# A change to a kernel

A Trainium2 kernel in Tile. Each change is traced through the code before it is run; then its result is given, and at the end why.

## The inputs

From the reference program:

~~~python
D_MODEL = 1024
BATCH = 1
SEQ = 2048
DEPTH = 1
GRID_W = 64
MEM_TOKENS = 256
MLSTM_HEADS = 4
MLSTM_QK_DIM = 64
MLSTM_V_DIM = 128
MLSTM_CHUNK = 64
MLSTM_CONV = 5
NA_HEADS = 8
NA_HEAD_DIM = 32
NA_WIN_ROWS = 8
NA_WIN_COLS = 16
MEM_HEADS = 4
MEM_HEAD_DIM = 64
N_BRANCH = 3
D_FF = 4 * D_MODEL
EPS = 1e-6
MLSTM_QK_W = MLSTM_HEADS * MLSTM_QK_DIM
MLSTM_V_W = MLSTM_HEADS * MLSTM_V_DIM
NA_W = NA_HEADS * NA_HEAD_DIM
MEM_W = MEM_HEADS * MEM_HEAD_DIM
IN_SPLITS = (2 * MLSTM_QK_W, MLSTM_V_W, MLSTM_V_W, 2 * MLSTM_HEADS, 2 * MLSTM_HEADS,
             3 * NA_W, MEM_W, N_BRANCH * D_MODEL)
D_IN = sum(IN_SPLITS)
kernel_name = 'hybrid_mlstm_natten_memxattn_block'
_drawn_inputs = setup_inputs
def setup_inputs(seed: int = 0) -> dict:
    key = jax.random.key(seed)
    ks = jax.random.split(key, 24)
    nrm = lambda k, shape, scale: jax.random.normal(k, shape, jnp.float32) * scale
    gain = lambda k, shape: 1.0 + 0.1 * jax.random.normal(k, shape, jnp.float32)
    L = DEPTH
    f_bias = (jnp.linspace(3.0, 6.0, MLSTM_HEADS, dtype=jnp.float32)[None, None, :]
              + nrm(ks[8], (L, 2, MLSTM_HEADS), 0.1))
    return {
        'x': nrm(ks[0], (BATCH, SEQ, D_MODEL), 1.0),
        'mem': nrm(ks[1], (BATCH, MEM_TOKENS, D_MODEL), 1.0),
        'g_mix': gain(ks[2], (L, D_MODEL)),
        'w_in': nrm(ks[3], (L, D_MODEL, D_IN), D_MODEL ** -0.5),
        'conv_w': nrm(ks[4], (L, MLSTM_CONV, 2 * MLSTM_QK_W), MLSTM_CONV ** -0.5),
        'conv_b': nrm(ks[5], (L, 2 * MLSTM_QK_W), 0.02),
        'b_igate': nrm(ks[6], (L, 2, MLSTM_HEADS), 0.1),
        'b_fgate': f_bias,
        'g_mlstm': gain(ks[7], (L, MLSTM_V_W)),
        'w_proj_mlstm': nrm(ks[9], (L, MLSTM_V_W, D_MODEL), MLSTM_V_W ** -0.5),
        'g_na_q': gain(ks[10], (L, NA_HEAD_DIM)),
        'g_na_k': gain(ks[11], (L, NA_HEAD_DIM)),
        'rpb': nrm(ks[12], (L, NA_HEADS, 2 * NA_WIN_ROWS - 1, 2 * NA_WIN_COLS - 1), 0.1),
        'w_proj_na': nrm(ks[13], (L, NA_W, D_MODEL), NA_W ** -0.5),
        'g_mem': gain(ks[14], (L, D_MODEL)),
        'w_mem_kv': nrm(ks[15], (L, D_MODEL, 2 * MEM_W), D_MODEL ** -0.5),
        'g_mem_q': gain(ks[16], (L, MEM_HEAD_DIM)),
        'g_mem_k': gain(ks[17], (L, MEM_HEAD_DIM)),
        'w_proj_mem': nrm(ks[18], (L, MEM_W, D_MODEL), MEM_W ** -0.5),
        'w_out': nrm(ks[19], (L, D_MODEL, D_MODEL), D_MODEL ** -0.5),
        'g_ffn': gain(ks[20], (L, D_MODEL)),
        'w_up': nrm(ks[21], (L, D_MODEL, D_FF), D_MODEL ** -0.5),
        'w_down': nrm(ks[22], (L, D_FF, D_MODEL), D_FF ** -0.5),
    }
def setup_inputs(seed=0):
    import zlib
    import numpy as np
    out = dict(_drawn_inputs(seed))
    spreads = {}
    factors = {'conv_b': 32.004,
     'b_igate': 64.0,
     'g_na_q': 6.629,
     'g_na_k': 6.582,
     'rpb': 28.737,
     'g_mem': 6.754,
     'g_mem_q': 8.0,
     'g_mem_k': 8.0,
     'g_mlstm': 7.255}
    for name, (base, spread) in spreads.items():
        noise = np.random.default_rng([zlib.crc32(name.encode()), seed]).standard_normal(out[name].shape)
        drawn = base * np.exp(spread * noise) if base else spread * noise
        out[name] = __import__('jax').numpy.asarray(drawn.astype(out[name].dtype))
    for name, factor in factors.items():
        out[name] = (out[name] * factor).astype(out[name].dtype)
    return out
~~~

## The kernel

This version passes the check below. Parts that the changes do not touch are left out, as marked.

~~~python
import numpy as np
import concourse.bass as bass
from concourse import mybir
F32 = mybir.dt.float32
F32R = mybir.dt.float32r
BF16 = mybir.dt.bfloat16
AF = mybir.ActivationFunctionType
ALU = mybir.AluOpType
AX = mybir.AxisListType
PSUM = bass.MemoryType.PSUM
DRAM = bass.MemoryType.DRAM
D = 1024
S = 2048
TB = 512
NB = S // TB
EPS = 1e-6
# ... lines 17 to 28 stand in the diff
    def ps(self, tag, shape=(128, 512)):
        self.n += 1
# ... lines 31 to 45 stand in the diff
        self.n += 1
        raw = self.p_w.tile([128, 2, 512], F32, name=f"wr_{self.n}", tag="wraw", bufs=2)
        nc.sync.dma_start(raw, src.rearrange("(k p) n -> p k n", p=128))
        w = self.p_w.tile([128, 2, 2, 512], F32R, name=f"ws_{self.n}", tag="wsp", bufs=6)
# ... lines 50 to 57 stand in the diff
        mm(out, lhs[0], rhs[1], start=False, stop=False)
        mm(out, lhs[1], rhs[0], start=False, stop=last)
    def run(self):
        tc = self.tc
        with tc.tile_pool(name="c", bufs=1) as self.p_c, \
             tc.tile_pool(name="dr", bufs=1, space=DRAM) as self.p_d, \
             tc.tile_pool(name="ps", bufs=1, space=PSUM) as self.p_ps_, \
             tc.tile_pool(name="w", bufs=1) as self.p_w, \
             tc.tile_pool(name="s2", bufs=14) as self.p_s2:
# ... lines 67 to 69 left out
            with tc.tile_pool(name="h", bufs=1) as self.p_h:
# ... lines 71 to 73 left out
                with tc.tile_pool(name="ml", bufs=1) as self.p_ml:
# ... lines 75 to 81 left out
    def debug(self):
        for k, ap in self.a.items():
            if k.startswith("dbg_"):
                src = self.scr[k[4:]]
                if isinstance(src, list):
# ... lines 87 to 90 left out
    def consts(self):
        nc, a = self.nc, self.a
        ct = lambda name, shape, dt=F32: self.p_c.tile(shape, dt, name=name)
        self.ident = ct("ident", [128, 128])
# ... lines 95 to 101 stand in the diff
    def scratch(self):
        d = lambda name, shape, dt=F32: self.p_d.tile(shape, dt, name=name)
        self.scr = dict(
            qk=d("s_qk", [128, 4, S]),
            v=[d(f"s_v{b}", [TB, 512]) for b in range(NB)],
            og=[d(f"s_o{b}", [TB, 512]) for b in range(NB)],
            gate=[d(f"s_g{b}", [24, 128, TB]) for b in range(NB)],
            qs=d("s_qs", [96, 8, 2, 8, 128]),
            ks=d("s_ks", [96, 8, S]),
            vna=d("s_vna", [S, 256]),
            hf=[d(f"s_hf{c}", [128, 512]) for c in range(S // 128)],
            hna=d("s_hna", [128, 2, 2, S]),
            hmem=d("s_hmem", [128, 2, 2, S]),
            x2=[d(f"s_x2{b}", [TB, D]) for b in range(NB)],
            ig=d("s_ig", [8, S]),
# ... lines 117 to 135 stand in the diff
        for t, src in enumerate(srcs):
            xt = src()
            ss = self.small(1)
# ... lines 139 to 142 left out
            nc.vector.scalar_tensor_tensor(xh, xt, r, gbc, ALU.mult, ALU.mult)
            for g in range(2):
                p = self.ps("tr", (128, 4, 128))
# ... lines 146 to 150 left out
                nc.scalar.activation(hi, p, AF.Copy)
                nc.vector.tensor_tensor(lo, p, hi.bitcast(F32), ALU.subtract)
# ... lines 153 to 159 left out
    def phase_1(self):
# ... lines 161 to 166 left out
        nc.scalar.activation(self.wif[:, 0], wif, AF.Copy)
        nc.vector.tensor_tensor(self.wif[:, 1], wif, self.wif[:, 0].bitcast(F32), ALU.subtract)
# ... lines 169 to 173 left out
        nc.vector.tensor_scalar(self.cw[:, 0:2], cw[:, 0:2], 1.0 / 16, None, ALU.mult)
        nc.vector.tensor_scalar(self.cw[:, 2:4], cw[:, 2:4], 0.5, None, ALU.mult)
# ... lines 176 to 180 left out
        nc.vector.tensor_scalar(self.gna[:, 0:1], gna[:, 0:1], 32 ** -0.5, None, ALU.mult)
        nc.vector.tensor_copy(self.gna[:, 1:2], gna[:, 1:2])
        self.mem_setup()
        for b in range(NB):
            self.block_a(b)
        self.drain()
    def wsrc(self, w, c0, rows=range(4)):
        return [w[q * 256:(q + 1) * 256, c0:c0 + 512] for q in rows]
    def lhs_tok(self, hT, k, t):
        sl = slice(t * 128, (t + 1) * 128)
        return hT[:, 0, k, sl], hT[:, 1, k, sl]
    def tok_group(self, lhsT, w, t):
        p = self.ps("mm")
        for k in range(8):
            wq, kk = w[k // 2], k % 2
            self.mm3(p, self.lhs_tok(lhsT, k, t), (wq[:, 0, kk], wq[:, 1, kk]), k == 0, k == 7)
        return p
    def ch_group(self, w, c, rhs, ks=range(8)):
        p = self.ps("mm")
        cs = slice(c * 128, (c + 1) * 128)
        for k in ks:
            wq, kk = w[k // 2], k % 2
            self.mm3(p, (wq[:, 0, kk, cs], wq[:, 1, kk, cs]), (rhs[:, 0, k], rhs[:, 1, k]), k == ks[0], k == ks[-1])
        return p
    def block_a(self, b):
# ... lines 206 to 220 stand in the diff
        s = self.s2([128, 512])
# ... lines 222 to 280 stand in the diff
        last = b == NB - 1
        n = TB + 2 if last else TB
        self.n += 1
        z = self.p_a.tile([128, TB + 6], F32, name=f"cz_{self.n}", tag="cz", bufs=2)
        nc.vector.tensor_copy(z[:, 0:4], self.halo[:, c])
        nc.scalar.activation(z[:, 4:4 + TB], p, AF.Copy)
# ... lines 287 to 291 left out
        nc.vector.tensor_scalar(y, z[:, 0:n], self.cw[:, c, 0:1], self.cw[:, c, 5:6], ALU.mult, ALU.add)
        for k in range(1, 5):
            nc.vector.scalar_tensor_tensor(y, z[:, k:k + n], self.cw[:, c, k:k + 1], y, ALU.mult, ALU.add)
        th = self.p_a.tile([128, TB + 2], F32, name=f"ct_{self.n}", tag="cy", bufs=3)[:, :n]
        nc.scalar.activation(th, y, AF.Tanh, scale=8.0 if c < 2 else 1.0)
        nc.vector.scalar_tensor_tensor(y, th, 1.0, y, ALU.add, ALU.mult)
        j0 = 2 if b == 0 else 0
        t0 = b * TB - 2
        nc.sync.dma_start(self.scr["qk"][:, c, t0 + j0:t0 + n], y[:, j0:n])
    def ml_consts(self):
        nc, p = self.nc, self.p_ml
        t = lambda name, shape, dt=F32: p.tile(shape, dt, name=name)
        self.mask = []
        for d in range(2):
# ... lines 306 to 310 left out
            self.mask.append(m)
# ... lines 312 to 319 left out
                                pattern=[[-1, 4], [0, 128]], channel_multiplier=1)
        self.ep = t("ep", [4, 2, 2, 64])
        nc.vector.memset(self.ep, 0.0)
        nc.gpsimd.affine_select(out=self.ep, in_=self.ep, compare_op=ALU.not_equal, fill=1.0, base=0,
                                pattern=[[-2, 2], [-1, 2], [0, 64]], channel_multiplier=1)
        self.rd = []
        for i in range(3):
            r = t(f"rd{i}", [36, 4, 128])
            nc.vector.memset(r, 0.0)
# ... lines 329 to 341 stand in the diff
        self.gml = t("gml", [128, 512])
# ... lines 343 to 349 stand in the diff
        nc = self.nc
        view = lambda ap: ap.rearrange("r (s t) -> (r s) t", t=128)
        f, e, u, l = [self.s2([128, 128]) for _ in range(4)]
        nc.sync.dma_start(f, view(self.scr["fg"]))
        nc.scalar.activation(e, f, AF.Abs)
        nc.scalar.activation(e, e, AF.Exp, scale=-1.0)
        nc.vector.tensor_scalar(u, e, 1.0, None, ALU.add)
        nc.scalar.activation(l, u, AF.Ln)
        nc.vector.scalar_tensor_tensor(u, u, -1.0, e, ALU.add, ALU.subtract)
        nc.scalar.activation(e, l, AF.Exp, scale=-1.0)
        nc.vector.tensor_tensor(u, u, e, ALU.mult)
        nc.vector.tensor_tensor(l, l, u, ALU.subtract)
        nc.vector.scalar_tensor_tensor(l, f, 0.0, l, ALU.min, ALU.subtract)
# ... lines 363 to 389 stand in the diff
        else:
# ... lines 391 to 419 stand in the diff
        first = c == (0 if d == 0 else 15)
        final = c == (15 if d == 0 else 0)
        tl = 127 if d == 0 else 0
# ... lines 423 to 429 stand in the diff
        self.nrd += 1
        nc.gpsimd.tensor_tensor(rd[0:4], self.bd, R["r"][:, cs].unsqueeze(1).to_broadcast([4, 4, 128]), ALU.mult)
        yield
        pd = self.ps("mx", (128, 4, 128))
        nc.tensor.matmul(pd, R["at"][:, cs], rd, start=True, stop=False)
        nc.tensor.matmul(pd, self.identb, self.mask[d], start=False, stop=True)
        de = self.s2([128, 4, 128])
        nc.scalar.activation(de, pd, AF.Exp)
        pt = self.s2([128, 4, 128])
        par = lambda x, i: x.rearrange("p (a b) t -> p a b t", b=2)[:, :, i]
        for i in range(2):
            psc = self.ps("mx", (128, 2, 128))
            hp = slice(i * 64, i * 64 + 64)
            for j in range(2):
                nc.tensor.matmul(psc[:, j], qk[hp, 2 + j], qk[hp, j], start=True, stop=True)
            nc.vector.tensor_tensor(par(pt, i), psc, par(de, i), ALU.mult)
        yield
        if not final:
# ... lines 448 to 458 stand in the diff
        for h in range(4):
            hp = slice((h % 2) * 64, (h % 2) * 64 + 64)
            o = pn[h % 2][:, h // 2]
            nc.tensor.matmul(o, pt[:, h], v1[:, h], start=True, stop=first)
            if not first:
                nc.tensor.matmul(o, qw[hp, h // 2], C[hp, h // 2], start=False, stop=True)
        if not final:
            pu = self.ps("mx", (128, 2, 129))
            for h in range(4):
                hp = slice((h % 2) * 64, (h % 2) * 64 + 64)
                nc.tensor.matmul(pu[hp, h // 2], kw[:, h], v1[:, h], start=True, stop=True)
            Cn = self.row("C%d" % d, (128, 2, 129))
            for j in range(2):
# ... lines 472 to 478 stand in the diff
        for j in range(2):
            nc.scalar.activation(den[:, j::2], pn[j][:, :, 128], AF.Abs)
        nc.vector.tensor_tensor(den, den, R["em"][:, cc], ALU.max)
        rec = self.small(4)
        nc.vector.reciprocal(rec, den)
        h = self.s2([128, 4, 128])
# ... lines 485 to 491 stand in the diff
        yield
        hf = self.s2([128, 4, 128])
        nc.sync.dma_start(hf, self.scr["hf"][c].rearrange("t (h e) -> t h e", h=4))
        og = self.s2([128, 512])
        nc.sync.dma_start(og, self.scr["og"][b][cs])
        nc.vector.tensor_tensor(h, h, hf, ALU.add)
        nc.gpsimd.tensor_tensor(hf, h, h, ALU.mult)
        ss = self.small(4)
        nc.vector.tensor_reduce(ss, hf, AX.X, ALU.add)
        rs = self.rstd(ss, 128)
        nc.vector.scalar_tensor_tensor(og, og, 1.0, self.gml, ALU.add, ALU.mult)
        nc.vector.tensor_tensor(h, h, rs.unsqueeze(2).to_broadcast([128, 4, 128]), ALU.mult)
        h2 = h.rearrange("p a b -> p (a b)")
        nc.vector.tensor_tensor(h2, h2, og, ALU.mult)
        yield
# ... lines 507 to 514 stand in the diff
        z = self.s2([128, 16, 32])
        nc.scalar.activation(z.rearrange("p a b -> p (a b)"), p, AF.Copy)
        sq = self.s2([128, 16, 32])
        nc.gpsimd.tensor_tensor(sq, z, z, ALU.mult)
        ss = self.small(16)
        nc.vector.tensor_reduce(ss, sq, AX.X, ALU.add)
        r = self.rstd(ss, 32)
        yield
        t0 = b * TB + t * 128
        for qk in range(2):
            for hg in range(2):
                i0 = qk * 8 + hg * 4
                zn = self.p_a.tile([128, 4, 3, 32], F32, name=f"zn{self.n}_{i0}_{t}_{b}", tag="zn", bufs=2)
                for h in range(4):
                    i = i0 + h
                    nc.vector.tensor_scalar(zn[:, h], z[:, i].unsqueeze(1).to_broadcast([128, 3, 32]), r[:, i:i + 1], None, ALU.mult)
                pt = self.ps("tr", (128, 4, 128))
                for h in range(4):
                    nc.tensor.transpose(pt[0:96, h], zn[:, h].rearrange("p a b -> p (a b)"), self.ident)
                st = self.s2([128, 512], F32R)
                g = self.gna[:, qk:qk + 1]
                lo = slice(64, 96) if qk == 0 else slice(32, 64)
                if qk == 0:
                    for half in range(2):
                        sv = st[:, half * 256:(half + 1) * 256].rearrange("p (a c) -> p a c", c=32)
                        pv = pt.rearrange("p h (r c) -> p (h r) c", c=64)[:, :, half * 32:half * 32 + 32]
                        nc.scalar.activation(sv[0:96], pv[0:96], AF.Copy, scale=g)
                        nc.vector.scalar_tensor_tensor(sv[lo], pv[lo], g[lo], sv[lo].bitcast(F32), ALU.mult, ALU.subtract)
                        dst = self.scr["qs"][:, 2 * b + t // 2, half, hg * 4:hg * 4 + 4, (t % 2) * 64:(t % 2) * 64 + 64]
                        nc.sync.dma_start(dst, sv[0:96].rearrange("p (h r) c -> p h (r c)", r=2).bitcast(F32))
                else:
                    sv = st.rearrange("p (h t) -> p h t", h=4)
                    nc.scalar.activation(sv[0:96], pt[0:96], AF.Copy, scale=g)
                    nc.vector.scalar_tensor_tensor(sv[lo], pt[lo], g[lo], sv[lo].bitcast(F32), ALU.mult, ALU.subtract)
                    nc.sync.dma_start(self.scr["ks"][:, hg * 4:hg * 4 + 4, t0:t0 + 128], sv[0:96].bitcast(F32))
            yield
    def na_group(self, g):
# ... lines 552 to 557 left out
        for hg in range(2):
# ... lines 559 to 564 left out
            for half in range(2):
# ... lines 566 to 578 left out
                for h in range(4):
                    psc = self.ps("mx")
# ... lines 581 to 583 left out
                    mx = self.small(1)
                    nc.vector.tensor_tensor_reduce(sb[:, :nk], psc[:, :nk], bias[:, h, :nk], -1.0, 3e38, ALU.add, ALU.min, mx)
                    sm = self.small(1)
                    nc.scalar.activation(sb[:, :nk], sb[:, :nk], AF.Exp, scale=-1.0, bias=mx, accum_out=sm)
                    rs = self.small(1)
                    nc.vector.reciprocal(rs, sm)
                    nc.vector.tensor_scalar(sb[:, :nk], sb[:, :nk], rs, None, ALU.mult)
# ... lines 591 to 594 left out
                    ptp = self.ps("tr", (128, 4, 128))
                    for j in range(nkt):
                        nc.tensor.transpose(ptp[0:120, j], sb[:, j * 120:(j + 1) * 120], self.ident)
                    pt = self.s2([120, 4, 128])
                    if h % 2 == 0:
                        nc.scalar.activation(pt[:, :nkt], ptp[0:120, :nkt], AF.Copy)
                    else:
                        nc.vector.tensor_copy(pt[:, :nkt], ptp[0:120, :nkt])
                    pts.append(pt)
                    yield
                po = self.ps("mx")[:, 0:128]
                for j, (r0, n) in enumerate(kts):
# ... lines 607 to 609 left out
                hv = ho.rearrange("p l (r c) -> p l r c", c=64)[:, :, :, half * 32:half * 32 + 32]
                pv = po.rearrange("p (r c) -> p r c", c=32)
                nc.scalar.activation(hv[:, 0], pv, AF.Copy)
                nc.vector.tensor_tensor(hv[:, 1], pv, hv[:, 0].bitcast(F32), ALU.subtract)
                yield
            nc.sync.dma_start(self.scr["hna"][:, :, hg, g * 256:(g + 1) * 256], ho.bitcast(F32))
    def mem_setup(self):
# ... lines 617 to 620 left out
        nc.vector.tensor_scalar(self.gmqk[:, 0:1], gq[:, 0:1], 0.125, None, ALU.mult)
        nc.vector.tensor_copy(self.gmqk[:, 1:2], gq[:, 1:2])
        self.mk1 = p_a.tile([128, 4, 256], F32R, name="mk1")
        self.mklo = p_a.tile([64, 4, 256], F32R, name="mklo")
        self.mv = p_a.tile([128, 2, 256], F32, name="mv")
# ... lines 626 to 632 stand in the diff
            nc.scalar.activation(z, p, AF.Copy)
            nc.vector.tensor_copy(self.mv[:, t], z[:, 256:512])
            pt = self.mem_norm(z[:, 0:256])
            hi = self.mk1[:, :, t * 128:(t + 1) * 128]
            nc.scalar.activation(hi, pt, AF.Copy, scale=self.gmqk[:, 1:2])
            nc.vector.scalar_tensor_tensor(self.mklo[:, :, t * 128:(t + 1) * 128], pt[0:64], self.gmqk[0:64, 1:2],
                                           hi[0:64].bitcast(F32), ALU.mult, ALU.subtract)
    def mem_norm(self, z):
        nc = self.nc
        z4 = z.rearrange("p (h e) -> p h e", h=4)
        sq = self.s2([128, 4, 64])
        nc.gpsimd.tensor_tensor(sq, z4, z4, ALU.mult)
        ss = self.small(4)
        nc.vector.tensor_reduce(ss, sq, AX.X, ALU.add)
        r = self.rstd(ss, 64)
        zn = self.s2([128, 4, 2, 64])
        for h in range(4):
            nc.vector.tensor_scalar(zn[:, h], z4[:, h].unsqueeze(1).to_broadcast([128, 2, 64]), r[:, h:h + 1], None, ALU.mult)
        pt = self.ps("tr", (128, 4, 128))
# ... lines 652 to 654 left out
    def mem_unit(self, b, t, z):
        nc = self.nc
        pt = self.mem_norm(z[:, 256:512])
        q = self.s2([128, 4, 128], F32R)
        g = self.gmqk[:, 0:1]
        nc.scalar.activation(q, pt, AF.Copy, scale=g)
        nc.vector.scalar_tensor_tensor(q[64:128], pt[64:128], g[64:128], q[64:128].bitcast(F32), ALU.mult, ALU.subtract)
        yield
        ptp = []
        for hp in range(2):
            psc = self.ps("mx", (128, 2, 256))
            for j in range(2):
                h = 2 * hp + j
                nc.tensor.matmul(psc[:, j], q[:, h], self.mk1[:, h], start=True, stop=False)
                nc.tensor.matmul(psc[:, j], q[0:64, h], self.mklo[:, h], start=False, stop=True)
            nm = self.small(2)
            nc.vector.tensor_reduce(nm, psc, AX.X, ALU.max, negate=True)
            sm = self.small(2)
            e = self.s2([128, 2, 256])
            for j in range(2):
                nc.scalar.activation(e[:, j], psc[:, j], AF.Exp, bias=nm[:, j:j + 1], accum_out=sm[:, j:j + 1])
            rs = self.small(2)
            nc.vector.reciprocal(rs, sm)
            for j in range(2):
                nc.vector.tensor_scalar(e[:, j], e[:, j], rs[:, j:j + 1], None, ALU.mult)
            tp = self.ps("tr", (128, 4, 128))
            for j in range(2):
                for kt in range(2):
                    nc.tensor.transpose(tp[:, 2 * j + kt], e[:, j, kt * 128:(kt + 1) * 128], self.ident)
            pT = self.s2([128, 4, 128])
            nc.scalar.activation(pT, tp, AF.Copy)
            ptp.append(pT)
            yield
        po = self.ps("mx", (128, 4, 128))
        for hp in range(2):
            for kt in range(2):
                for j in range(2):
                    h = 2 * hp + j
                    nc.tensor.matmul(po[j * 64:(j + 1) * 64, hp], self.mv[:, kt, h * 64:(h + 1) * 64], ptp[hp][:, 2 * j + kt],
                                     start=kt == 0, stop=kt == 1, tile_position=(0, j * 64))
        ho = self.s2([128, 2, 2, 128], F32R)
        nc.scalar.activation(ho[:, 0], po[:, 0:2], AF.Copy)
        nc.vector.tensor_tensor(ho[:, 1], po[:, 0:2], ho[:, 0].bitcast(F32), ALU.subtract)
        t0 = b * TB + t * 128
        nc.sync.dma_start(self.scr["hmem"][:, :, :, t0:t0 + 128], ho.bitcast(F32))
        yield
    def phase_3(self):
        for b in reversed(range(NB)):
            self.block_b1(b)
    def block_b1(self, b):
        nc, a = self.nc, self.a
        mix = self.p_b.tile([128, 2, 8, TB], F32R, name=f"mix{b}", tag="mix", bufs=2)
        ts = slice(b * TB, (b + 1) * TB)
        nc.sync.dma_start(mix[:, :, 0:4].bitcast(F32), self.scr["hm"][b])
        for l in range(2):
            nc.sync.dma_start(mix[:, l, 4:6].bitcast(F32), self.scr["hna"][:, l, :, ts])
            nc.sync.dma_start(mix[:, l, 6:8].bitcast(F32), self.scr["hmem"][:, l, :, ts])
# ... lines 712 to 720 stand in the diff
                for br in range(3):
                    g = self.s2([128, 512])
                    nc.sync.dma_start(g, self.scr["gate"][b][br * 8 + n])
                    p = self.ch_group(w, cc, mix, kr[br])
                    nc.vector.scalar_tensor_tensor(g, g, 1.0, p, ALU.add, ALU.mult)
                    if acc is None:
                        acc = g
                    else:
                        nc.vector.tensor_tensor(acc, acc, g, ALU.add)
                    self.pump(1)
# ... lines 731 to 737 stand in the diff
                nc.sync.dma_start(xr, a["x"][r0:r0 + 128, half * 512:half * 512 + 512])
                p = self.tok_group(yT, w, t)
                nc.vector.tensor_tensor(xr, xr, p, ALU.add)
                nc.sync.dma_start(self.scr["x2"][b][t * 128:(t + 1) * 128, half * 512:half * 512 + 512], xr)
                self.pump(1)
    def phase_4(self):
        nc, a = self.nc, self.a
        nc.sync.dma_start(self.gbc, a["g_ffn"])
        for b in reversed(range(NB)):
            acc = []
            def loader(t, b=b, acc=acc):
                def load():
                    x = self.p_m.tile([128, D], F32, name=f"acc{b}_{t}", tag="acc", bufs=8)
                    nc.sync.dma_start(x, self.scr["x2"][b][t * 128:(t + 1) * 128])
                    acc.append(x)
                    return x
                return load
            xT = self.p_m.tile([128, 2, 8, TB], F32R, name=f"x2T{b}", tag="x2T", bufs=1)
            self.norm_transpose([loader(t) for t in range(4)], xT)
# ... lines 757 to 764 stand in the diff
                        nc.scalar.activation(r, p, AF.Relu)
                        s = self.s2([128, 512])
                        nc.vector.scalar_tensor_tensor(s, p, 0.0, r, ALU.max, ALU.mult)
                        t_ = self.p_m.tile([128, 2, TB], F32R, name=f"aT{b}_{c}_{half}_{cc}", tag="aT", bufs=11)
                        nc.scalar.activation(t_[:, 0], s, AF.Copy)
# ... lines 770 to 777 stand in the diff
                        for k in range(8):
                            wq, kk = w[k // 2], k % 2
                            self.mm3(p, (aT[k][:, 0, ts], aT[k][:, 1, ts]), (wq[:, 0, kk], wq[:, 1, kk]), k == 0, k == 7)
                        x = acc[t][:, half * 512:half * 512 + 512]
                        nc.vector.tensor_tensor(x, x, p, ALU.add)
                        if c == 3:
                            r0 = b * TB + t * 128
                            nc.sync.dma_start(a["out"][r0:r0 + 128, half * 512:half * 512 + 512], x)
class PsPool:
    BUFS = dict(mm=2, tr=2, mx=4)
    def __init__(self, pool):
        self.pool = pool
    def tile(self, shape, dt, name, tag, padded_shape=None):
        n = int(np.prod(shape[1:]))
        t = self.pool.tile([128, 512], dt, name=name, tag=tag, bufs=self.BUFS[tag])
        t = t[:, :n]
        if len(shape) == 3:
            t = t.rearrange("p (a b) -> p a b", b=shape[2])
        return t
def _rpb_layout(rpb):
    h = rpb.shape[0]
# ... lines 799 to 801 left out
    for half in range(2):
        for c in range(32):
            qc = half * 32 + c
            cs = min(max(qc - 8, 0), 48)
            for kc in range(cs, cs + 16):
                for pat, rng in ((0, range(3, 11)), (1, range(15))):
                    for dr in rng:
                        idx[pat, half, c, dr, kc - 24 * half] = dr * 31 + (kc - qc + 15)
    out = padded[:, idx]
    return np.ascontiguousarray(out.transpose(1, 2, 3, 0, 4, 5)).reshape(2, 2, 32, h, 600)
def layout(inp):
# ... lines 813 to 823 left out
    return dict(
        x=g["x"], mem=g["mem"], g_mix=bc(g["g_mix"]), g_ffn=bc(g["g_ffn"]), g_mem=bc(g["g_mem"]),
        w_in=w, w_if=wif.reshape(8, 128, 100).transpose(1, 0, 2), b_if=bif,
# ... lines 827 to 830 left out
        w_proj_na=g["w_proj_na"], w_proj_mem=g["w_proj_mem"], w_out=g["w_out"],
        w_up=g["w_up"], w_down=g["w_down"])
# ... lines 833 to 847 left out
~~~

## The check

Each version is built for the chip and then run in the instruction-level simulator with its race detector on. The run must end, and the outputs must be finite and agree with the reference within bounds. A version can fail by a data race, a semaphore race, a deadlock, NaN or inf, wrong values, a read of memory that it has not written, or a refusal by the build. The simulator fills memory that was never written with NaN and refuses most reads of bytes that still belong to an earlier tile. Tile gives a tile its slot at its first write; tiles of one tag take their slots in the order in which the code first writes them, while other ready work may be reordered; a deadlock over slots is found when the kernel is built.

## Change 1, to the kernel above

~~~diff
--- before.py
+++ after.py
@@ -17,12 +17,18 @@
 NEG = -1e30
 FF = 4096
 ROWS, GW = 32, 64
+GATES_1 = {0: [], 1: [], 2: [2], 3: [3]}
+GATES_2 = [1, 0]
+SPILL = [0, 1]
+RATE = {0: 3, 1: 3, 2: 3, 3: 4}
+RATE_2 = 3
 PIECES = dict(qk=0, v=512, o=1024, naqk=1552, navm=2064, gate=2576)
 class Body:
     def __init__(self, tc, a):
         self.tc, self.nc, self.a = tc, tc.nc, a
         self.n = 0
-        self.todo = []
+        self.todo, self.soon = [], []
+        self.wplan, self.wnext = self.plan(), None
     def s2(self, shape, dt=F32, bufs=None):
         self.n += 1
         return self.p_s2.tile(shape, dt, name=f"s2_{self.n}", tag="s2", padded_shape=None)
@@ -31,15 +37,15 @@
         return self.p_ps.tile(list(shape), F32, name=f"{tag}_{self.n}", tag=tag, padded_shape=[128, 512] if len(shape) == 2 else None)
     def pump(self, k):
         for _ in range(k):
-            while self.todo:
-                g = self.todo[0]
+            while self.soon or self.todo:
+                q = self.soon or self.todo
                 try:
-                    next(g)
+                    next(q[0])
                     break
                 except StopIteration:
-                    self.todo.pop(0)
+                    q.pop(0)
     def drain(self):
-        while self.todo:
+        while self.soon or self.todo:
             self.pump(1)
     def wquarter(self, src):
         nc = self.nc
@@ -50,8 +56,33 @@
         nc.scalar.activation(w[:, 0], raw, AF.Copy)
         nc.vector.tensor_tensor(w[:, 1], raw, w[:, 0].bitcast(F32), ALU.subtract)
         return w
-    def wpiece(self, srcs):
-        return [self.wquarter(s) for s in srcs]
+    def plan(self):
+        a = self.a
+        win = a["w_in"]
+        out = [self.wsrc(a["w_mem_kv"], 0)]
+        gates = [self.wsrc(win, PIECES["gate"] + 512 * j) for j in range(6)]
+        for b in range(NB):
+            out += [self.wsrc(win, PIECES[n]) for n in ("naqk", "navm", "qk", "v", "o")]
+            for g in GATES_1[b]:
+                out += gates
+        for g in GATES_2:
+            out += gates
+        for b in range(NB):
+            for half in range(2):
+                cols = slice(half * 512, half * 512 + 512)
+                out.append([a["w_proj_mlstm"][0:256, cols], a["w_proj_mlstm"][256:512, cols],
+                            a["w_proj_na"][:, cols], a["w_proj_mem"][:, cols]])
+            out += [self.wsrc(a["w_out"], 512 * j) for j in range(2)]
+        for b in range(NB):
+            for c in range(4):
+                out += [self.wsrc(a["w_up"], c * 1024 + 512 * j) for j in range(2)]
+                out += [[a["w_down"][c * 1024 + q * 256:c * 1024 + (q + 1) * 256, j * 512:j * 512 + 512] for q in range(4)]
+                        for j in range(2)]
+        return out
+    def take(self):
+        w = self.wnext or [self.wquarter(s) for s in self.wplan.pop(0)]
+        self.wnext = [self.wquarter(s) for s in self.wplan.pop(0)] if self.wplan else None
+        return w
     def mm3(self, out, lhs, rhs, first, last):
         mm = self.nc.tensor.matmul
         mm(out, lhs[0], rhs[0], start=first, stop=False)
@@ -95,7 +126,7 @@
         nc.vector.memset(self.ident, 0.0)
         nc.gpsimd.affine_select(out=self.ident, in_=self.ident, compare_op=ALU.not_equal, fill=1.0,
                                 base=0, pattern=[[-1, 128]], channel_multiplier=1)
-        self.mhalf = ct("mhalf", [128, 64])
+        self.mhalf = ct("mhalf", [128, 16])
         nc.vector.memset(self.mhalf, -0.5)
         self.gbc = ct("gbc", [128, D])
         nc.sync.dma_start(self.gbc, a["g_mix"])
@@ -117,19 +148,19 @@
             fg=d("s_fg", [8, S]),
             lf=d("s_lf", [8, S]),
             hm=[d(f"s_hm{b}", [128, 2, 4, TB]) for b in range(NB)],
-            hT=[d(f"s_hT{b}", [128, 2, 8, TB]) for b in range(NB - 1)],
+            hT={b: d(f"s_hT{b}", [128, 2, 8, TB]) for b in SPILL},
         )
     def rstd(self, ss, n, out=None):
         nc = self.nc
         k = ss.shape[1]
         self.n += 1
-        r = self.p_c.tile([128, 64], F32, name=f"rs_{self.n}", tag="rs", bufs=4)[:, :k] if out is None else out
+        r = self.p_c.tile([128, 16], F32, name=f"rs_{self.n}", tag="rs", bufs=12)[:, :k] if out is None else out
         nc.gpsimd.tensor_scalar(r, ss, 1.0 / n, EPS, ALU.mult, ALU.add)
         nc.gpsimd.tensor_tensor(r, r, self.mhalf[:, :k], ALU.pow)
         return r
     def small(self, k):
         self.n += 1
-        return self.p_c.tile([128, 64], F32, name=f"sm_{self.n}", tag="sm", bufs=8)[:, :k]
+        return self.p_c.tile([128, 16], F32, name=f"sm_{self.n}", tag="sm", bufs=32)[:, :k]
     def norm_transpose(self, srcs, dst, gbc=None):
         nc = self.nc
         gbc = self.gbc if gbc is None else gbc
@@ -206,15 +237,29 @@
         nc, a = self.nc, self.a
         hT = self.p_h.tile([128, 2, 8, TB], F32R, name=f"hT{b}", tag="hT", bufs=1)
         self.norm_transpose([self.x_loader(a["x"][b * TB + t * 128:b * TB + (t + 1) * 128]) for t in range(4)], hT)
-        self.hT = hT
-        if b < NB - 1:
+        if b in SPILL:
             nc.sync.dma_start(self.scr["hT"][b], hT.bitcast(F32))
-        win = a["w_in"]
-        w = self.wpiece(self.wsrc(win, PIECES["qk"]))
+        w = self.take()
+        for t in range(4):
+            p = self.tok_group(hT, w, t)
+            self.soon.append(self.na_qk(b, t, p))
+            self.pump(RATE[b])
+        w = self.take()
+        for t in range(4):
+            p = self.tok_group(hT, w, t)
+            s = self.s2([128, 512])
+            nc.scalar.activation(s, p, AF.Copy)
+            r0 = b * TB + t * 128
+            nc.sync.dma_start(self.scr["vna"][r0:r0 + 128], s[:, 0:256])
+            self.soon.append(self.mem_unit(b, t, s))
+            self.pump(RATE[b])
+        w = self.take()
         for c in range(4):
             p = self.ch_group(w, c, hT)
             self.conv(b, c, p)
-            self.pump(1)
+            self.pump(RATE[b])
+        for g in {0: [0], 1: [1, 2], 2: [3, 4], 3: [5, 6, 7]}[b]:
+            self.todo.append(self.na_group(g))
         p = self.ps("mm", (128, 512))
         for k in range(8):
             self.mm3(p[0:100], (self.wif[:, 0, k], self.wif[:, 1, k]), (hT[:, 0, k], hT[:, 1, k]), k == 0, k == 7)
@@ -222,59 +267,52 @@
         nc.scalar.activation(s[0:100], p[0:100], AF.Identity, bias=self.bif)
         for j, name in enumerate(("ig", "ig", "fg", "fg")):
             nc.sync.dma_start(self.scr[name][4 * (j % 2):4 * (j % 2) + 4, b * TB:(b + 1) * TB], s[32 * j:32 * j + 4])
-        w = self.wpiece(self.wsrc(win, PIECES["naqk"]))
-        for t in range(4):
-            p = self.tok_group(hT, w, t)
-            self.todo.insert(0, self.na_qk(b, t, p))
-            self.pump(2)
-        w = self.wpiece(self.wsrc(win, PIECES["navm"]))
-        for t in range(4):
-            p = self.tok_group(hT, w, t)
-            s = self.s2([128, 512])
-            nc.scalar.activation(s, p, AF.Copy)
-            r0 = b * TB + t * 128
-            nc.sync.dma_start(self.scr["vna"][r0:r0 + 128], s[:, 0:256])
-            for _ in self.mem_unit(b, t, s):
-                pass
-            self.pump(2)
-        for g in {0: [0], 1: [1, 2], 2: [3, 4], 3: [5, 6, 7]}[b]:
-            self.todo.append(self.na_group(g))
-        w = self.wpiece(self.wsrc(win, PIECES["v"]))
+        w = self.take()
         for t in range(4):
             p = self.tok_group(hT, w, t)
             s = self.s2([128, 512])
             nc.scalar.activation(s, p, AF.Copy)
             nc.sync.dma_start(self.scr["v"][b][t * 128:(t + 1) * 128], s)
-            self.pump(6)
-        w = self.wpiece(self.wsrc(win, PIECES["o"]))
+            self.pump(RATE[b])
+        w = self.take()
         for t in range(4):
             p = self.tok_group(hT, w, t)
             s = self.s2([128, 512])
             nc.scalar.activation(s, p, AF.Tanh, scale=0.5)
             nc.sync.dma_start(self.scr["og"][b][t * 128:(t + 1) * 128], s)
-            self.pump(6)
+            self.pump(RATE[b])
+        if GATES_1[b]:
+            self.gates(b, hT, RATE[b])
+    def gates(self, b, hT, rate):
+        for j in range(6):
+            w = self.take()
+            for c in range(4):
+                p = self.ch_group(w, c, hT)
+                s = self.s2([128, 512])
+                self.nc.scalar.activation(s, p, AF.Tanh, scale=0.5)
+                self.nc.sync.dma_start(self.scr["gate"][b][4 * j + c], s)
+                self.pump(rate)
     def phase_2(self):
         nc, a = self.nc, self.a
         self.ml_consts()
         self.ml_logsig()
-        for b in range(NB):
-            self.todo.append(self.ml_block(0, b))
-        for b in reversed(range(NB)):
-            self.todo.append(self.ml_block(1, b))
-        for b in reversed(range(NB)):
-            if b < NB - 1:
-                hT = self.p_h.tile([128, 2, 8, TB], F32R, name=f"hT{b}g", tag="hT", bufs=1)
-                nc.sync.dma_start(hT.bitcast(F32), self.scr["hT"][b])
-            else:
-                hT = self.hT
-            for j in range(6):
-                w = self.wpiece(self.wsrc(a["w_in"], PIECES["gate"] + 512 * j))
-                for c in range(4):
-                    p = self.ch_group(w, c, hT)
-                    s = self.s2([128, 512])
-                    nc.scalar.activation(s, p, AF.Tanh, scale=0.5)
-                    nc.sync.dma_start(self.scr["gate"][b][4 * j + c], s)
-                    self.pump(2)
+        fwd = (x for b in range(NB) for x in self.ml_block(0, b))
+        bwd = (x for b in reversed(range(NB)) for x in self.ml_block(1, b))
+        def both():
+            live = [fwd, bwd]
+            while live:
+                for g in list(live):
+                    try:
+                        next(g)
+                    except StopIteration:
+                        live.remove(g)
+                yield
+        self.hdone = set()
+        self.todo.append(both())
+        for b in GATES_2:
+            hT = self.p_h.tile([128, 2, 8, TB], F32R, name=f"hT{b}g", tag="hT", bufs=1)
+            nc.sync.dma_start(hT.bitcast(F32), self.scr["hT"][b])
+            self.gates(b, hT, RATE_2)
         self.drain()
     def conv(self, b, c, p):
         nc = self.nc
@@ -329,13 +367,13 @@
             nc.vector.tensor_copy(r[32:36], self.bd)
             self.rd.append(r)
         self.nrd = 0
-        self.at = []
-        for i in range(2):
+        self.at = [[], []]
+        for i in range(4):
             r = t(f"at{i}", [36, TB])
             nc.vector.memset(r, 0.0)
             nc.vector.memset(r[0:4], 1.0)
-            self.at.append(r)
-        self.nat = 0
+            self.at[i % 2].append(r)
+        self.nat = [0, 0]
         self.carry = [None, None]
         self.rows = {}
         self.state = [None, None]
@@ -343,7 +381,7 @@
         raw = self.s2([128, 512])
         nc.sync.dma_start(raw, self.a["g_mlstm"])
         nc.vector.tensor_scalar(self.gml, raw, 0.5, None, ALU.mult)
-    def row(self, tag, shape=(36, TB), bufs=2):
+    def row(self, tag, shape, bufs=2):
         self.n += 1
         return self.p_ml.tile(list(shape), F32, name=f"{tag}_{self.n}", tag=tag, bufs=bufs)
     def ml_logsig(self):
@@ -363,27 +401,21 @@
         nc.sync.dma_start(view(self.scr["lf"]), l)
     def ml_block(self, d, b):
         nc = self.nc
-        ig = self.row("r_i", (4, TB))
-        lf = self.row("r_f", (4, TB))
+        ig = self.row("r_i", (4, TB), bufs=2)
+        lf = self.row("r_f", (4, TB), bufs=2)
         nc.sync.dma_start(ig, self.scr["ig"][4 * d:4 * d + 4, b * TB:(b + 1) * TB])
         nc.sync.dma_start(lf, self.scr["lf"][4 * d:4 * d + 4, b * TB:(b + 1) * TB])
         self.ml_rows(d, b, ig, lf)
         yield
         cs = range(4 * b, 4 * b + 4)
-        if d == 0:
-            for c in cs:
-                yield from self.ml_chunk(0, c)
-        else:
-            mix = self.p_ml.tile([128, 2, 4, TB], F32R, name=f"hm{b}", tag="hm", bufs=1)
-            for c in reversed(cs):
-                yield from self.ml_chunk(1, c, mix)
-            nc.sync.dma_start(self.scr["hm"][b], mix.bitcast(F32))
+        for c in (cs if d == 0 else reversed(cs)):
+            yield from self.ml_chunk(d, c)
     def ml_rows(self, d, b, ig, lf):
         nc = self.nc
         rev = (lambda x: x[:, ::-1]) if d else (lambda x: x)
         bs = self.row("r_b", (4, TB), bufs=1)
         nc.vector.tensor_tensor_scan(rev(bs), self.reset, rev(lf), 0.0, ALU.mult, ALU.add)
-        m = self.row("r_m", (4, TB + 1), bufs=2)
+        m = self.row(f"r_m{d}", (4, TB + 1), bufs=2)
         cm, ce = (m[:, 1:], m[:, 0:1]) if d == 0 else (m[:, :TB], m[:, TB:])
         if self.carry[d] is None:
             nc.vector.memset(ce, NEG)
@@ -391,29 +423,24 @@
             nc.vector.tensor_copy(ce, self.carry[d])
         nc.vector.tensor_tensor_scan(rev(cm), rev(lf), rev(ig), ce, ALU.add, ALU.max)
         self.carry[d] = m[:, TB:] if d == 0 else m[:, 0:1]
-        at = self.at[self.nat % 2]
-        self.nat += 1
+        at = self.at[d][self.nat[d] % 2]
+        self.nat[d] += 1
         nc.vector.tensor_tensor(at[32:36], ig, bs, ALU.subtract)
-        r = self.row("r_r", (4, TB))
+        r = self.row(f"r_r{d}", (4, TB), bufs=2)
         nc.vector.tensor_tensor(r, bs, cm, ALU.subtract)
-        w = self.row("r_w", (4, TB), bufs=1)
+        w = self.row(f"r_w{d}", (4, TB), bufs=2)
         ms = (m[:, 0:TB] if d == 0 else m[:, 1:]).rearrange("p (c t) -> p c t", t=128)
         ms = ms[:, :, 0:1] if d == 0 else ms[:, :, 127:128]
         nc.vector.tensor_tensor(w.rearrange("p (c t) -> p c t", t=128), r.rearrange("p (c t) -> p c t", t=128),
                                 ms.to_broadcast([4, 4, 128]), ALU.add)
         nc.scalar.activation(w, w, AF.Exp)
-        wb = self.row("r_wb", (128, 2, TB), bufs=2)
-        for j in range(2):
-            p = self.ps("mx")
-            nc.tensor.matmul(p, self.ep[:, j].rearrange("p a b -> p (a b)"), w, start=True, stop=True)
-            nc.scalar.activation(wb[:, j], p, AF.Copy)
         p = self.ps("mx", (128, 4, 128))
         for c in range(4):
             nc.tensor.transpose(p[:, c, 0:4], cm[:, c * 128:(c + 1) * 128], self.ident[0:4, 0:4])
-        em = self.row("r_em", (128, 4, 4))
+        em = self.row(f"r_em{d}", (128, 4, 4))
         nc.scalar.activation(em, p[:, :, 0:4], AF.Exp, scale=-1.0)
-        self.rows[d, b] = dict(at=at, r=r, wb=wb, em=em)
-    def ml_chunk(self, d, c, mix=None):
+        self.rows[d, b] = dict(at=at, r=r, w=w, em=em)
+    def ml_chunk(self, d, c):
         nc = self.nc
         b, cc = c // 4, c % 4
         cs = slice(cc * 128, cc * 128 + 128)
@@ -423,7 +450,7 @@
         R = self.rows[d, b]
         qk = self.s2([128, 4, 128])
         nc.sync.dma_start(qk, self.scr["qk"][:, :, c * 128:(c + 1) * 128])
-        v1 = self.p_ml.tile([128, 4, 129], F32, name=f"v1_{d}_{c}", tag="v1", bufs=2)
+        v1 = self.p_ml.tile([128, 4, 129], F32, name=f"v1_{d}_{c}", tag="v1", bufs=4)
         nc.gpsimd.memset(v1[:, :, 128:129], 1.0)
         nc.sync.dma_start(v1[:, :, 0:128], self.scr["v"][b][cs].rearrange("t (h e) -> t h e", h=4))
         rd = self.rd[self.nrd % 3]
@@ -448,11 +475,16 @@
             pk = self.ps("mx", (128, 4, 64))
             for j in range(2):
                 nc.tensor.transpose(pk.rearrange("p a b -> p (a b)")[:, j * 128:(j + 1) * 128], qk[:, 2 + j], self.ident)
-            kw = self.row("kw", (128, 4, 64))
+            kw = self.row("kw", (128, 4, 64), bufs=3)
             nc.vector.tensor_tensor(kw, pk, de[:, :, tl:tl + 1].to_broadcast([128, 4, 64]), ALU.mult)
         if not first:
-            qw = self.row("qw", (128, 2, 128))
-            nc.gpsimd.tensor_tensor(qw, qk[:, 0:2], R["wb"][:, :, cs], ALU.mult)
+            pw = self.ps("mx", (128, 2, 128))
+            for j in range(2):
+                nc.tensor.matmul(pw[:, j], self.ep[:, j].rearrange("p a b -> p (a b)"), R["w"][:, cs], start=True, stop=True)
+            wb = self.row("wb", (128, 2, 128), bufs=3)
+            nc.scalar.activation(wb, pw, AF.Copy)
+            qw = self.row("qw", (128, 2, 128), bufs=3)
+            nc.gpsimd.tensor_tensor(qw, qk[:, 0:2], wb, ALU.mult)
         yield
         C = self.state[d]
         pn = [self.ps("mx", (128, 2, 129)) for _ in range(2)]
@@ -472,7 +504,7 @@
                 if first:
                     nc.vector.tensor_copy(Cn[:, j], pu[:, j])
                 else:
-                    nc.vector.scalar_tensor_tensor(Cn[:, j], C[:, j], R["wb"][:, j, cc * 128 + tl:cc * 128 + tl + 1],
+                    nc.vector.scalar_tensor_tensor(Cn[:, j], C[:, j], wb[:, j, tl:tl + 1],
                                                    pu[:, j], ALU.mult, ALU.add)
             self.state[d] = Cn
         den = self.small(4)
@@ -485,7 +517,8 @@
         for j in range(2):
             nc.vector.tensor_tensor(par(h, j), pn[j][:, :, 0:128],
                                     rec[:, j::2].unsqueeze(2).to_broadcast([128, 2, 128]), ALU.mult)
-        if d == 0:
+        if c not in self.hdone:
+            self.hdone.add(c)
             nc.sync.dma_start(self.scr["hf"][c], h.rearrange("p a b -> p (a b)"))
             yield
             return
@@ -507,8 +540,12 @@
         p = self.ps("tr", (128, 4, 128))
         for j in range(4):
             nc.tensor.transpose(p[:, j], h[:, j], self.ident)
-        nc.scalar.activation(mix[:, 0, 0:4, cs], p, AF.Copy)
-        nc.vector.tensor_tensor(mix[:, 1, 0:4, cs], p, mix[:, 0, 0:4, cs].bitcast(F32), ALU.subtract)
+        self.n += 1
+        hm = self.p_ml.tile([128, 2, 4, 128], F32R, name=f"hm_{self.n}", tag="hm", bufs=2)
+        nc.scalar.activation(hm[:, 0], p, AF.Copy)
+        nc.vector.tensor_tensor(hm[:, 1], p, hm[:, 0].bitcast(F32), ALU.subtract)
+        for l in range(2):
+            nc.sync.dma_start(self.scr["hm"][b][:, l, :, cs], hm[:, l].bitcast(F32))
         yield
     def na_qk(self, b, t, p):
         nc = self.nc
@@ -626,7 +663,7 @@
         mT = self.p_h.tile([128, 2, 8, TB], F32R, name="memT", tag="hT", bufs=1)
         gbc = self.x_loader(a["g_mem"])()
         self.norm_transpose([self.x_loader(a["mem"][t * 128:(t + 1) * 128]) for t in range(2)], mT, gbc)
-        w = self.wpiece(self.wsrc(a["w_mem_kv"], 0))
+        w = self.take()
         for t in range(2):
             p = self.tok_group(mT, w, t)
             z = self.s2([128, 512])
@@ -712,9 +749,7 @@
         yT = self.p_b.tile([128, 2, 8, TB], F32R, name=f"yT{b}", tag="yT", bufs=1)
         kr = [range(0, 4), range(4, 6), range(6, 8)]
         for half in range(2):
-            cols = slice(half * 512, half * 512 + 512)
-            w = self.wpiece([a["w_proj_mlstm"][0:256, cols], a["w_proj_mlstm"][256:512, cols],
-                             a["w_proj_na"][:, cols], a["w_proj_mem"][:, cols]])
+            w = self.take()
             for cc in range(4):
                 n = half * 4 + cc
                 acc = None
@@ -731,7 +766,7 @@
                 nc.scalar.activation(yT[:, 0, n], acc, AF.Copy, scale=0.5)
                 nc.vector.scalar_tensor_tensor(yT[:, 1, n], acc, 0.5, yT[:, 0, n].bitcast(F32), ALU.mult, ALU.subtract)
         for half in range(2):
-            w = self.wpiece(self.wsrc(a["w_out"], half * 512))
+            w = self.take()
             for t in range(4):
                 xr = self.s2([128, 512])
                 r0 = b * TB + t * 128
@@ -757,8 +792,7 @@
             for c in range(4):
                 aT = []
                 for half in range(2):
-                    f0 = c * 1024 + half * 512
-                    w = self.wpiece(self.wsrc(a["w_up"], f0))
+                    w = self.take()
                     for cc in range(4):
                         p = self.ch_group(w, cc, xT)
                         r = self.s2([128, 512])
@@ -770,8 +804,7 @@
                         nc.vector.tensor_tensor(t_[:, 1], s, t_[:, 0].bitcast(F32), ALU.subtract)
                         aT.append(t_)
                 for half in range(2):
-                    w = self.wpiece([a["w_down"][c * 1024 + q * 256:c * 1024 + (q + 1) * 256, half * 512:half * 512 + 512]
-                                     for q in range(4)])
+                    w = self.take()
                     for t in range(4):
                         p = self.ps("mm")
                         ts = slice(t * 128, (t + 1) * 128)
~~~

### Trace

1. The diff, hunk by hunk.
 - Header: new schedule constants, `soon`, `wplan`, `wnext`.
 - `pump`/`drain`: `soon` is served before `todo`.
 - `plan`/`take`: one list of weight pieces, each prefetched one piece ahead (tags `wraw` bufs=2, `wsp` bufs=6).
 - `consts`, `rstd`, `small`: tiles shrink to 16 columns; `rs` 4 to 12 slots, `sm` 8 to 32.
 - `scratch`: `hT` is a dict over `SPILL`.
 - `block_a`: order becomes naqk, navm, qk, if, v, o, gates; `na_qk` and `mem_unit` go to `soon`.
 - `phase_2`: forward and backward mLSTM alternate; gates for blocks 1 and 0 only.
 - `ml_consts`, `row`, `ml_block`, `ml_rows`, `ml_chunk`: per-direction tags, four `at` tiles, `wb` per chunk, `hm` per chunk, `hdone`.
 - `mem_setup`, `block_b1`, `phase_4`: `wpiece` replaced by `take`.

2. Does the order of `take` match `plan`? `mem_setup` runs first and takes w_mem_kv. Block 0 takes naqk, navm, qk, v, o; block 1 the same; blocks 2 and 3 add six gate pieces each through `GATES_1`. Phase 2 takes 6 + 6. Phase 3 takes two projection pieces and two w_out pieces per block. Phase 4 takes, per c, two up and two down. The plan has the same sequence, and after the last pop `if self.wplan else None` ends it. The order closes.

3. Does prefetch deadlock on `wsp`? `take` asks for 4 + 4 tiles over 6 slots, so next-piece quarters 2 and 3 wait for current quarters 0 and 1. Those are released by matmuls of the current piece, which need `mm` PSUM and `s2` slots, never the waiting quarters. The two waiting raws fill `wraw`, but no earlier `wsp` tile needs another raw. Other ready work may be reordered past the stalled write, so the build finds no cycle here.

4. Can `soon` starve the `mm` slots, since `na_qk` first reads `p` when it is pumped? `na_qk` has three yields: one after `rstd`, two in the `qk` loop. `RATE` is 3, so trip t=0 spends all three; at t=1 the first `next` raises StopIteration, pops, and goes on to the new generator. Each `p` is copied in its own trip. `mem_unit` has four yields: t=0 gives m0 three, t=1 gives m0 one and m1 two, t=2 gives m1 two and m2 one, t=3 gives m2 three, and m3 follows in the conv loop. Only the copied `s` waits, in `s2`. This closes.

5. Does `na_group` read `ks`, `qs` or `vna` too early? It is appended to `todo` after the qk piece, and `soon` is served first, so all of the block's `na_qk` bodies are issued before. `vna` is written in line. Closed.

6. `s2` has 14 slots. In phase 2 a chain carries at most a few tiles over a yield (qk, de, pt, later h), two chains do so, and one gate tile `s` is added. That stays below 14. In phase 1 the printed `na_group` part carries up to four `pts`, and a `mem_unit` carries q and two pT besides one or two waiting `s`. No exhaustion shows, though some lines of `na_group` are left out.

7. The `rd` ring of three: a chain writes `rd[0:4]` before its first yield and reads it after. Between these the other chain takes one step and writes at most one other entry. No overwrite. `kw`, `wb` and `qw` have 3 slots with at most two chains holding one. `pn` takes two `mx` banks and `pu` a third, all inside one step. `C%d` keeps old and new state in two slots.

8. `wb` in the state update is read only under the `else` of `if first`, and `if not first` wrote it in the preceding step of that same generator. `R["w"]` is written by `ml_rows` and kept per block in `r_w{d}`. GpSimd reads `wb` from SBUF, not PSUM; ScalarE evacuates `pw`, as the Trainium skill's PSUM page requires. Closed.

9. `hdone`: chunk c gets its first visitor's `hf` write, and c is added in the same statement group; the second visitor reads it in a later step. For c=7, forward arrives first; for c=8, backward. `hf` is a DRAM tile, so the read is ordered. `hT` is spilled for 0 and 1 and read for 1 and 0. `hm` is written per chunk for l=0 and 1, complete after `drain`. The largest k seen is 16, equal to the new width. Closed.

10. Space in phase 2. Pools c, w, s2, h and ml are open together, because `ml` is nested inside `h`. Does the set still fit? Bytes per partition:
 - c: ident 512, mhalf 64, gbc 4096, rs 12 x 64 = 768, sm 32 x 64 = 2048; total 7488.
 - w: `wraw` 2 x 4096 = 8192, `wsp` 6 x 8192 = 49152; total 57344.
 - s2: 14 x 2048 = 28672.
 - h: hT 2 x 8 x 512 x 4 = 32768.
 - Subtotal 126272.

11. The ml pool after the change:
 - r_i 4096, r_f 4096, r_b 2048: 10240.
 - r_m0 and r_m1, 4 x 2052 = 8208; r_r 4 x 2048 = 8192; r_w 8192; r_em 4 x 64 = 256: 24848.
 - wb, kw, qw, 3 x 1024 each: 9216.
 - hm 2 x 4096 = 8192; v1 4 x 2064 = 8256; at 4 x 2048 = 8192; C 4 x 1032 = 4128: 28768.
 - Sum 73072.
 - Constants: ep 1024, rd 3 x 2048 = 6144, gml 2048, bd (4 x 128 floats) 2048, reset (512 columns) 2048: 13312.
 - Sum 86384, before the two masks and `identb`.

12. Together 126272 + 86384 = 212656. The Trainium skill's SBUF page gives 224 KiB active less 16 KiB of descriptor scratch, about 208 KiB, which is 212992. Only 336 bytes remain for two masks and `identb`. Each mask feeds a 512-column `pd`; even in bf16 that is 2 x 1024, and a 128-column identity is 256: 2304 bytes, total 214960, over by 1968. In fp32 the total is 217264, over by 4272. The allocations of `mask`, `identb`, `bd` and `reset` are left out; their sizes are inferred from their uses.

13. Does this count agree with the passing version? Before: c 7936, w 57344, s2 28672, h 32768, sum 126720. Its ml rows: r_i, r_f, r_b 10240; r_m 4104; r_r 4096; r_w 2048; r_wb 8192; r_em 128; hm 16384; v1 4128; at 4096; kw and qw 4096; C 4128; sum 61640. With 13312 and 2304 to 4608 the total is 203976 to 206280, which fits. The change adds 11432 to ml and saves 448 in c, a net 10984 against a margin of 6712 to 9016. Halving `reset` to bf16 would still leave the total about 900 bytes over.

14. Weighing. Weight order, generator order, slot cycles and first writes close. The space sum for `ml` beside `hT` and six split weight tiles exceeds the limit under every plausible size of the hidden constants, though by only 1 to 4 KiB. The shrinking of `hm` and removal of the full-block `wb` do not pay for doubled `r_m`, `r_r`, `at` and `v1` and quadrupled `r_w`. An allocation refusal at build time would come before any run, so the forecast is a refusal for space, with doubt over the unseen constants and the exact limit.

Verdict before the run: the build refuses it (chance of passing: 27 in 100).

### Result

The version was refused by the build.

~~~text
ValueError: Not enough space for pool "ml" with 86.875 kb per partition, max_allocated=0 in MemoryType.SB. There was 84.53125 kb per partition left
  Pool allocated at kernel.py:105
  line 878, in kernel: Body(tc, a).run()
  line 93, in run: with tc.tile_pool(name="c", bufs=1) as self.p_c, \
~~~

## Trying a fix

Steps 10 to 13 found this. The message puts "ml" at 86.875 kb against 84.53125 kb left: 2400 bytes over. The new per-direction `r_w{d}` tags hold four 2048-byte tiles; one per direction frees 4096, since a block's `w` is last read before that direction's next `ml_rows`.

~~~diff
--- before.py
+++ after.py
@@ -429,5 +429,5 @@
         r = self.row(f"r_r{d}", (4, TB), bufs=2)
         nc.vector.tensor_tensor(r, bs, cm, ALU.subtract)
-        w = self.row(f"r_w{d}", (4, TB), bufs=2)
+        w = self.row(f"r_w{d}", (4, TB), bufs=1)
         ms = (m[:, 0:TB] if d == 0 else m[:, 1:]).rearrange("p (c t) -> p c t", t=128)
         ms = ms[:, :, 0:1] if d == 0 else ms[:, :, 127:128]
~~~

The pool falls from 88960 to 84864 bytes, 1696 below the 86560 left. Each direction keeps its own slot, and its next `w` waits only for matmuls that stand earlier in the same generator, so no cycle over slots should arise. Pools opened in other phases sit above a smaller pool `c`. The risk is a second fault hidden by the refusal, such as the prefetch over six `wsp` slots or the `s2` count with the left-out lines of `na_group`. Chance of passing: 80 in 100.

The patched version passed the check.

The run confirms that one `r_w{d}` slot per direction makes "ml" fit, and that no second fault shows in the check; the patched version was not run on a chip. The patch cures the fault for the check. It gives up only the chance to write a direction's next `w` before its current block's last reads. Putting `v1` back at bufs=2 would also free enough: 4160 bytes.

## Why change 1 failed

All SBUF pools open together share the usable SBUF of a partition, and here every slot of a tag counts in full, padded to 32 bytes. Before the change both directions shared the row tags and `w` had one slot, with `wb` made from it inside `ml_rows`. By the same count "ml" then took 77440 bytes against 86112 left. The change grew it by 11520 net, while smaller `rs`, `sm` and `mhalf` tiles freed only 448.

On a chip. The build refuses this version, so no program exists and nothing reaches a chip.

The trace in hindsight. Right, and by the right cause. Steps 10 to 12 decided it. Step 11's "4 x 2052 = 8208", "4 x 2064 = 8256" and "4 x 1032 = 4128" fall short as allocations: SBUF tiles pad to 32 bytes, so 8320, 8320 and 4224, which is 272 more. With bf16 masks and `identb` (2304), 86384 + 2304 + 272 gives the message's size exactly. Step 12's "over by 1968" is 2400: that 272, and 160 bytes by which the space left falls short of the 86720 that step 10's count leaves. Step 4's "`RATE` is 3" is false for block 3, where it is 4; its closure survives. Steps 6, 11 and 12 rested on left-out lines; the exact match supports the guessed sizes of `mask`, `identb`, `bd` and `reset`. Step 13's "adds 11432 to ml" leaves out the same padding: the growth is 11520, and its net 10984 is 11072. No second fault was named, and none showed in the patched version.

To carry over. When a change splits shared buffers per direction and raises `bufs`, add up every open SBUF pool in bytes with each tile padded to 32 bytes per partition, and set it against the usable SBUF per partition; a tile freed elsewhere may not pay for the copies.
